# A change to a kernel

A Trainium2 kernel in Tile. Each change is traced through the code before it is run; then its result is given, and at the end why.

## The inputs

From the reference program:

~~~python
D_MODEL = 1024
BATCH = 1
SEQ = 256
DEPTH = 1
HEAD_DIM = 64
SB_HEADS = (D_MODEL // 2) // HEAD_DIM
DIFF_HEADS = (D_MODEL // 2) // (2 * HEAD_DIM)
SB_WIDTH = SB_HEADS * HEAD_DIM
DIFF_WIDTH = DIFF_HEADS * 2 * HEAD_DIM
MIX_WIDTH = SB_WIDTH + DIFF_WIDTH
IN_WIDTH = 3 * MIX_WIDTH
D_FF = -(-8 * D_MODEL // (3 * 256)) * 256
Q_BLOCK = 128
ROPE_THETA = 10000.0
NORM_EPS = 1e-6
SUBLN_EPS = 1e-5
DEPTH_2 = 2
N_Q_HEADS = 8
N_KV_HEADS = 2
Q_PER_KV = N_Q_HEADS // N_KV_HEADS
WINDOW = 128
ATTN_BLOCK = 128
ATTN_Q_WIDTH = N_Q_HEADS * HEAD_DIM
ATTN_KV_WIDTH = N_KV_HEADS * HEAD_DIM
N_RET_HEADS = 8
RET_KEY_DIM = 32
RET_VAL_DIM = 64
RET_CHUNK = 128
RET_QK_WIDTH = N_RET_HEADS * RET_KEY_DIM
RET_V_WIDTH = N_RET_HEADS * RET_VAL_DIM
D_FF_DENSE = 2816
N_EXPERTS = 8
TOP_K = 2
D_FF_EXPERT = 1408
N_DENSE_LAYERS = (DEPTH_2 + 1) // 2
N_MOE_LAYERS = DEPTH_2 // 2
IN_WIDTH_2 = sum(IN_SIZES)
DEEPNORM_ALPHA = (2 * DEPTH_2) ** 0.25
DEEPNORM_BETA = (8 * DEPTH_2) ** -0.25
def setup_inputs(seed=0):
    out = dict(first_inputs(seed))
    for name, value in second_inputs(seed + 1).items():
        if name != "x":
            out[name + "_2"] = value
    return out
def setup_inputs(seed=0):
    import zlib
    import numpy as np
    out = dict(_drawn_inputs(seed))
    spreads = {}
    factors = {'diff_q_norm_g': 4.317,
     'diff_k_norm_g': 5.42,
     'lambda_q1': 55.884,
     'lambda_k2': 2.822,
     'diff_subln_g': 4.792,
     'ffn_norm_g': 4.291,
     'ln_emb_g_2': 2.692,
     'ln_emb_b_2': 2.697,
     'b_gate_2': 52.355,
     'sink_logits_2': 61.75,
     'decay_fwd_2': 21.896,
     'decay_bwd_2': 22.016,
     'w_o_attn_2': 2.729,
     'router_b_2': 52.558}
    for name, (base, spread) in spreads.items():
        noise = np.random.default_rng([zlib.crc32(name.encode()), seed]).standard_normal(out[name].shape)
        drawn = base * np.exp(spread * noise) if base else spread * noise
        out[name] = jnp.asarray(drawn.astype(out[name].dtype))
    for name, factor in factors.items():
        out[name] = (out[name] * factor).astype(out[name].dtype)
    return out
~~~

## The kernel

This version passes the check below. Parts that the changes do not touch are left out, as marked.

~~~python
import math
from contextlib import ExitStack
import numpy as np
import concourse.bass as bass
import concourse.tile as tile
from concourse import mybir
from concourse._compat import with_exitstack
import concourse._compat as _compat
def _warn_once_fixed(msg, *args, **kwargs):
    kwargs.pop("level", None)
_compat.warn_once_per_call_stack = _warn_once_fixed
_compat.log.warn_once_per_call_stack = _warn_once_fixed
try:
    bass.log.warn_once_per_call_stack = _warn_once_fixed
except Exception:
    pass
F32 = mybir.dt.float32
F32R = mybir.dt.float32r
I32 = mybir.dt.int32
AF = mybir.ActivationFunctionType
OP = mybir.AluOpType
AX = mybir.AxisListType
P = 128
S = 256
D = 1024
KD = D // P
DFF = 2816
FFE = 1408
NE = 8
NEG = -1.0e30
ALPHA = 4.0 ** 0.25
RAW_BUFS = 4
PIECES = 6
LAM0 = 0.8 - 0.6 * math.exp(-0.3 * 0)
KEEP = 3 * P
EXP_LN = "natural_log_exp_and_others"
_C = {}
# ... lines 38 to 73 left out
CONSTS = _const_pack()
class Null:
    def __getattr__(self, n):
        return self
    def __call__(self, *a, **k):
        return self
    def __getitem__(self, i):
        return self
    def __enter__(self):
        return self
    def __exit__(self, *a):
        return False
    def __gt__(self, o):
        return self
class Weights:
    def __init__(self, b, plan):
        self.b, self.plan = b, plan
        self.pieces, self.where = [], []
        for i, (name, r0, kt, c0, n, perm, phase) in enumerate(plan or []):
            for k in range(0, kt, 2):
                self.pieces.append((i, k, min(2, kt - k), n, perm))
                self.where.append(phase)
        left = {}
        for i in reversed(range(len(self.where))):
            ph, extra, tail = self.where[i]
            j = left[ph] = left.get(ph, -1) + 1
            self.where[i] = -ph if j < tail else ph if j % (PIECES + extra) < extra else None
        self.raw, self.conv = {}, {}
        self.wide = {}
# ... lines 103 to 109 left out
    def want(self, name, r0, kt, c0, n, perm=False):
        if self.dry:
            self.list.append((name, r0, kt, c0, n, perm, (self.b.nphase, self.b.extra, self.b.tail)))
            return [(min(2, kt - k), Null(), Null()) for k in range(0, kt, 2)]
        out = []
# ... lines 115 to 123 left out
    def done(self, n=1):
        self.done_ += n
    def load(self):
        i = self.nraw
        name, r0, kt, c0, n, _, _ = self.plan[i]
        j = (i - self.x0) % (RAW_BUFS + len(self.b.rawx)) if i >= self.x0 else RAW_BUFS
        raw = self.b.rawx[j]() if j < len(self.b.rawx) else self.b.rawp.tile([P, 4, 512], F32, name="raw")
# ... lines 131 to 138 left out
    def convert(self):
# ... lines 140 to 144 left out
        if self.where[self.nconv] is None:
            hi, lo = self.b.wh.tile([P, 2, 512], F32R, name="wh"), self.b.wl.tile([P, 2, 512], F32R, name="wl")
        elif self.where[self.nconv] < 0:
            assert self.where[self.nconv] == -self.b.nphase
            hi, lo = (self.b.b4([2, 512], "wt", F32R) for _ in range(2))
        else:
            assert self.where[self.nconv] == self.b.nphase
            hi, lo = (self.b.tmp.tile([P, 2, 512], F32R, name="wx", tag="wx", bufs=2 * self.b.extra)
                      for _ in range(2))
        m = n
        if self.plan[i][:4:3] in self.wide:
            rw = self.wide[self.plan[i][:4:3]]
            m += rw.shape[-1] // 2
            r = self.plan[i][1] // P + k
            nc.gpsimd.tensor_copy(hi[:, :kn, n:m], rw[:, r:r + kn, :m - n])
            nc.gpsimd.tensor_copy(lo[:, :kn, n:m], rw[:, r:r + kn, m - n:])
        if perm:
            for j in range(kn):
                s = src[:, j].rearrange("p (g i d) -> p i g d", g=2, i=4)
                h, o = (v[:, j, :n].rearrange("p (i g d) -> p i g d", g=2, i=4) for v in (hi, lo))
                nc.scalar.activation(h, s, AF.Copy)
                nc.vector.tensor_sub(o, s, h)
        else:
            nc.scalar.activation(hi[:, :kn, :n], src, AF.Copy)
            nc.vector.tensor_sub(lo[:, :kn, :n], src, hi[:, :kn, :n])
        self.conv[self.nconv] = (hi[:, :kn, :m], lo[:, :kn, :m])
        self.nconv += 1
        self.left[i] -= 1
# ... lines 173 to 181 left out
        for _ in range(1 if self.nconv > self.used + 1 else 2):
# ... lines 183 to 189 left out
    def ahead(self, n):
        for _ in range(0 if self.dry else n):
            self.convert()
    def free(self):
        w = self.where[self.nconv]
        if w is not None and abs(w) != self.b.nphase:
            return False
        n = sum(self.where[i] == w for i in range(self.lag, self.nconv))
        if self.nconv - self.lag >= self.b.ahead:
            return False
        return n < (PIECES if w is None else self.b.extra if w > 0 else self.b.tail)
class Build:
    def __init__(self, tc, ctx, a, out, stop=None, start=None, plan=None):
        self.tc, self.nc, self.a, self.out = tc, tc.nc, a, out
        self.stop, self.start = stop, start
        pool = lambda name, bufs, **kw: ctx.enter_context(tc.tile_pool(name=name, bufs=bufs, **kw))
# ... lines 206 to 220 left out
    def weight(self, name):
        ap = self.a[name[0]]
        for i in name[1:]:
            if isinstance(i, str):
                if i not in self.regs:
                    t, j = self.place if i[0] == "p" else self.order, int(i[1:])
                    self.regs[i] = self.nc.sync.value_load(t[0:1, j:j + 1], min_val=0, max_val=NE - 1)
                ap = ap[bass.ds(self.regs[i], 1)][0]
            else:
                ap = ap[i]
        return ap
    def phase(self, name, b4, b2, b1, extra=0, ahead=99, rawx=(), tail=0):
        self.rawx, self.W.x0 = rawx, self.W.nraw
        self.nphase += 1
        self.extra, self.tail = extra, tail
        self.ahead = ahead
        if self.tmp is not None:
            self.tmpcm.__exit__(None, None, None)
        self.tmpcm = self.tc.tile_pool(name=name, bufs=1, reuse_waits="tile")
        self.tmp = self.tmpcm.__enter__()
        self.nb = {"b4": b4, "b2": b2, "b1": b1}
    def spawn(self, g, delay=0):
        def late():
            for _ in range(delay):
                yield
            yield from g
        t = late()
        self.threads.append(t)
        return t
    def step(self):
        for t in list(self.threads):
            if next(t, "end") == "end":
                self.threads.remove(t)
    def tick(self, work=1.0):
        self.W.pump()
        self.work += work
        if self.work >= 0.99:
            self.work = 0.0
            self.step()
    def join(self, *ts):
        while any(t in self.threads for t in ts):
            self.tick()
    def join_all(self):
        while self.threads:
            self.tick()
    def _view(self, v, shape):
        if len(shape) == 2:
            v = v.rearrange("p (a b) -> p a b", a=shape[0])
        elif len(shape) == 3:
            v = v.rearrange("p (a b c) -> p a b c", a=shape[0], b=shape[1])
        return v
    def _b(self, shape, name, dt, tag, cap):
        n = 1
        for s in shape:
            n *= s
        assert n <= cap
        t = self.tmp.tile([P, cap], dt, name=name, tag=tag, bufs=self.nb[tag])
        return self._view(t[:, :n], shape)
    def b4(self, shape, name, dt=F32):
        return self._b(shape, name, dt, "b4", 1024)
    def b2(self, shape, name, dt=F32):
        return self._b(shape, name, dt, "b2", 512)
    def b1(self, shape, name, dt=F32):
        return self._b(shape, name, dt, "b1", 256)
    def vtile(self, name):
        return self.act.tile([P, D], F32, name=name, tag="vec", bufs=3)
    def bank(self, shape, name="bank"):
        t = self.ps.tile([P, 512], F32, name=name, tag="bank")
        n = 1
        for s in shape:
            n *= s
        return self._view(t[:, :n], shape)
    def c(self, n, a=0, b=None):
        assert n != "ident"
        s, e = _C[n]
        t, s, e = (self.kept, s + KEEP, e + KEEP) if s < 0 else (self.cpack, s, e)
        return t[:, s + a:e if b is None else s + b]
    def xT_tiles(self, name="xT"):
        h = self.act.tile([P, KD, S], F32R, name=name + "h", tag="xTh", bufs=2)
        l = self.act.tile([P, KD, S], F32R, name=name + "l", tag="xTl", bufs=2)
        return h, l
    def nat_tiles(self, name):
        return [self.act.tile([P, D], F32, name=f"{name}{t}", tag="xnat", bufs=2) for t in range(2)]
    def mm3(self, out, xh, xl, wh, wl, start, stop):
        mm = self.nc.tensor.matmul
        mm(out, xh, wh, start=start, stop=False)
        mm(out, xh, wl, start=False, stop=False)
        mm(out, xl, wh, start=False, stop=stop)
    def nat_unit(self, ps, x, t, k0, piece, start, stop):
        kn, wh, wl = piece
        ts = slice(t * P, (t + 1) * P)
        for k in range(kn):
            self.mm3(ps, x[0][:, k0 + k, ts], x[1][:, k0 + k, ts], wh[:, k], wl[:, k],
                     start and k == 0, stop and k == kn - 1)
# ... lines 315 to 357 left out
    def transposed(self, name, c0, n, x, perm=False, kt=KD):
# ... lines 359 to 377 left out
        return ps
    def split(self, hi, lo, src, scale=None):
        nc = self.nc
        if scale is None:
            nc.scalar.activation(hi, src, AF.Copy)
            nc.vector.tensor_sub(lo, src, hi)
        else:
            nc.scalar.activation(hi, src, AF.Copy, scale=scale)
            nc.vector.scalar_tensor_tensor(lo, src, scale, hi, op0=OP.mult, op1=OP.subtract)
    def to_T(self, x, src, t, k0=0, nk=KD, scale=None, s0=0, late=None):
        ts = slice(t * P, (t + 1) * P)
        for g in range(0, nk, 4):
            n = min(4, nk - g)
            ps = self.bank([n, P], "tp")
            for k in range(n):
                self.nc.tensor.transpose(ps[:, k], src[:, s0 + (g + k) * P:s0 + (g + k + 1) * P], self.ident)
            hi, lo = (v[:, k0 + g:k0 + g + n, ts] for v in x)
            if late is None:
                self.split(hi, lo, ps, scale)
            else:
                self.nc.scalar.activation(hi, ps, AF.Copy)
                late.append(lambda a=(lo, ps, hi): self.nc.vector.tensor_sub(*a))
    def rstd(self, out, ms, eps, n=1):
        nc = self.nc
        nc.gpsimd.tensor_scalar(out, ms, eps, None, op0=OP.add)
        nc.gpsimd.tensor_tensor(out, out, self.mhalf[:, :n], op=OP.pow)
    def vec(self, src, name="vec", eng=None):
        t = self.vtile(name)
        (eng or self.nc.gpsimd).dma_start(t, src[None, :].to_broadcast([P, D]))
        return t
    def bcast(self, src, n, name):
        t = self.small.tile([P, n], F32, name=name, bufs=2)
        self.nc.gpsimd.dma_start(t, src[None, :].to_broadcast([P, n]))
        return t
    def rms_half(self, st, x, hf, dve=False):
        if hf == 0:
            st["ms"] = self.small.tile([P, 2], F32, name="ms")
            st["h"] = self.vtile("h")
        sl = slice(hf * 512, (hf + 1) * 512)
        if dve:
            self.nc.vector.scalar_tensor_tensor(st["h"][:, sl], x[:, sl], 1.0 / 1024.0, x[:, sl], op0=OP.mult,
                                                op1=OP.mult, accum_out=st["ms"][:, hf:hf + 1])
        else:
            self.nc.scalar.activation(st["h"][:, sl], x[:, sl], AF.Square, scale=1.0 / 32.0,
                                      accum_out=st["ms"][:, hf:hf + 1])
    def rms_apply(self, st, x, g):
        nc = self.nc
        ms, h = st["ms"], st["h"]
        rs = self.small.tile([P, 1], F32, name="rs")
        nc.gpsimd.tensor_scalar(rs, ms[:, 0:1], ms[:, 1:2], 1e-6, op0=OP.add, op1=OP.add)
        nc.gpsimd.tensor_tensor(rs, rs, self.mhalf[:, :1], op=OP.pow)
        for i in range(2):
            sl = slice(i * 512, (i + 1) * 512)
            nc.vector.scalar_tensor_tensor(h[:, sl], x[:, sl], rs, g[i] if isinstance(g, list) else g[:, sl],
                                           op0=OP.mult, op1=OP.mult)
        return h
    def ln_half(self, st, x, hf):
        if hf == 0:
            st["st"] = self.small.tile([P, 2, 6], F32, name="lnst")
        self.nc.vector.bn_stats(st["st"][:, hf], x[:, hf * 512:(hf + 1) * 512])
    def ln_apply(self, st, x, g, b):
        nc = self.nc
        mv = self.small.tile([P, 2], F32, name="lnmv")
        nc.vector.bn_aggr(mv, st["st"])
        rs = self.small.tile([P, 1], F32, name="rs")
        self.rstd(rs, mv[:, 1:2], 1e-5)
        for i in range(2):
            sl = slice(i * 512, (i + 1) * 512)
            nc.vector.scalar_tensor_tensor(x[:, sl], x[:, sl], mv[:, 0:1], g[:, sl], op0=OP.subtract, op1=OP.mult)
            nc.vector.scalar_tensor_tensor(x[:, sl], x[:, sl], rs, b[:, sl], op0=OP.mult, op1=OP.add)
    def residual(self, x, scale, ln):
        vecs, st = [], [{}, {}]
        def finish(t, hf=None, ps=None):
            if t is None:
                if ln:
                    vecs.extend(self.vec(v) for v in ln)
                return
            if hf is None:
                if ln:
                    self.ln_apply(st[t], x[t], *vecs)
                return
            sl = slice(hf * 512, (hf + 1) * 512)
            if scale == 1.0:
                self.nc.vector.tensor_add(x[t][:, sl], x[t][:, sl], ps)
            else:
                self.nc.vector.scalar_tensor_tensor(x[t][:, sl], x[t][:, sl], scale, ps, op0=OP.mult, op1=OP.add)
            if ln:
                self.ln_half(st[t], x[t], hf)
        return finish
    def transition(self, gen, acc, finish, T):
        W = self.W
# ... lines 469 to 483 left out
    def setup(self):
# ... lines 485 to 487 left out
        self.ident = self.const.tile([P, P], F32, name="ident")
# ... lines 489 to 503 left out
        self.mhalf = self.const.tile([P, 8], F32, name="mhalf")
        nc.vector.memset(self.mhalf, -0.5)
        self.nones = self.const.tile([P, P], F32, name="nones")
        nc.vector.memset(self.nones, -1.0)
        self.kept = self.const.tile([P, KEEP], F32, name="kept")
        n = P + KEEP
        self.cpack = self.const.tile([P, max(CONSTS.shape[1] - n, 2048)], F32, name="cpack")
        split = _C["cos0"][0]
        nc.sync.dma_start(self.cpack[:, split:CONSTS.shape[1] - n], a["consts"][:, n + split:])
        def rest():
            nc.sync.dma_start(self.cpack[:, :split], a["consts"][:, n:n + split])
            nc.sync.dma_start(self.kept, a["consts"][:, P:n])
# ... lines 516 to 541 left out
    def accs(self):
        return [[self.bank([512], "acc") for _ in range(2)] for _ in range(2)]
    def swiglu_dense(self, xT, T, w1, w3, w2, finish, nextT):
        nc = self.nc
        self.phase("ffn" + w1[0], 4, 4, 0, 4)
        acc = hT = None
        chunks = [(0, 512), (512, 512), (1024, 256)] + [(c, 512) for c in range(1280, DFF, 512)]
        for i, (c0, n) in enumerate(chunks):
# ... lines 550 to 554 left out
            if i == 1:
                hT = self.b4([4, S], "hTh", F32R), self.b4([4, S], "hTl", F32R)
                for t in range(2):
                    self.to_T(hT, h[t], t, 0, 4)
# ... lines 559 to 562 left out
            if i:
                new = self.b4([4, S], "hTh", F32R), self.b4([4, S], "hTl", F32R)
                for j, r in enumerate(h):
                    self.split(*(v[:, 2 * j:2 * j + 2] for v in new), r)
# ... lines 567 to 573 left out
    def rotary(self):
# ... lines 575 to 581 left out
        for i, (nm, sc) in enumerate((("q", 0.125), ("k", 1.0))):
# ... lines 583 to 585 left out
            for t in range(2):
                A, B = (tab[:, 4 * i + 2 * t + j].rearrange("p (a b) -> p a b", a=2) for j in range(2))
# ... lines 588 to 592 left out
    def lam(self, out, lv):
        nc = self.nc
        lj = lv[:, 4]
        ls = self.small.tile([1, 2], F32, name="ls", bufs=1)
# ... lines 597 to 599 left out
        le = self.small.tile([1, 2], F32, name="le", bufs=1)
        nc.scalar.activation(le, ls, AF.Exp)
        nl1 = self.small.tile([1, 1], F32, name="nl1", bufs=1)
# ... lines 603 to 608 left out
    def block1(self):
        nc, a = self.nc, self.a
        x = self.x
        self.phase("attn", 9, 12, 0, tail=1)
        rotary = self.rotary()
        next(rotary)
# ... lines 615 to 635 left out
        def between():
            self.to_T(xT, h[1], 1)
            self.rest()
        self.W.budget = 0
        dq = self.natural(w, 1536, 512, xT, between=between, pieces=True)
        for nm in "qk":
            dT[nm] = self.b4([4, S], "d" + nm + "T")
        tq = [self.spawn(self.diff_rope(dq[t], rot["q", t], dT["q"], t), t) for t in range(2)]
        nlam = self.small.tile([P, 1], F32, name="nlam", bufs=1)
# ... lines 645 to 647 left out
        tk = [self.spawn(self.diff_rope(dk[t], rot["k", t], dT["k"], t), t) for t in range(2)]
        qT, kT = self.b4([4, S], "sqT"), self.b4([4, S], "skT")
        def value(dst, c0, name):
            ps = self.natural(w, c0, 512, xT)
            for t in range(2):
                dst.append(self.b2([512], name))
            nc.vector.tensor_copy(dst[0], ps[0])
            nc.scalar.activation(dst[1], ps[1], AF.Copy)
        mixT = self.xT_tiles("mixT")
        vd, vs = [], []
        td = [self.spawn(self.diff(t, dT, vd, nlam, gs, mixT, tk + tq + [tl]), 1 + 4 * t) for t in range(2)]
        ts = []
        for i in range(2):
            for dst, c0, sc in ((qT, 0, 0.125), (kT, 512, 1.0)):
                ps = self.transposed(w, c0 + 256 * i, 256, xT)
                nc.scalar.activation(dst[:, 2 * i:2 * i + 2], ps[0], AF.Copy, scale=sc)
            ts += [self.spawn(self.stick(2 * i + j, qT, kT, vs, mixT), 1 + 2 * j) for j in range(2)]
        value(vs, 1024, "sv")
        value(vd, 2560, "dv")
        self.join(*ts)
        wo = ("w_o", 0)
        acc = self.accs()
        for _ in self.down(wo, acc, 0, 512, [v[:, 0:4] for v in mixT], True, False):
            pass
        self.join(*td)
        g2 = self.vec(a["ffn_norm_g"][0])
        st, h2 = [{}, {}], {}
        xT2 = self.xT_tiles()
        def finish(t, hf=None, ps=None):
            if hf is None:
                h2[t] = self.rms_apply(st[t], x[t], g2)
                return
            sl = slice(hf * 512, (hf + 1) * 512)
            nc.vector.tensor_add(x[t][:, sl], x[t][:, sl], ps)
            self.rms_half(st[t], x[t], hf)
        T = lambda t, late=None: self.to_T(xT2, h2[t], t, late=late)
        self.transition(self.down(wo, acc, 512, 512, [v[:, 4:8] for v in mixT], False, True), acc, finish, T)
        if self.stop == "b1":
            ln = None
            nextT = None
        else:
            ln = [a[f"ln_emb_{v}_2"] for v in "gb"]
            self.nextx(x)
            nextT = self.nextT
        self.swiglu_dense(xT2, T, ("w_gate", 0), ("w_up", 0), ("w_down", 0), self.residual(x, 1.0, ln), nextT)
    def nextx(self, x):
        cell = []
        def T(t, late=None):
            if not cell:
                cell.append(self.xT_tiles())
                self.xT = cell[0]
            self.to_T(cell[0], x[t], t, late=late)
        self.nextT = T
    def diff_rope(self, ps, rot, dst, t):
        nc = self.nc
        A, B = rot
        sq = self.b2([512], "dsq")
        nc.scalar.activation(sq, ps, AF.Square, scale=0.125)
        ms = self.small.tile([P, 8], F32, name="dms")
        nc.vector.tensor_reduce(ms, sq.rearrange("p (g d) -> p g d", g=8), axis=AX.X, op=OP.add)
        rs = self.small.tile([P, 8], F32, name="drs")
        self.rstd(rs, ms, 1e-6, 8)
        yield
        n = self.b2([8, 2, 32], "dn")
        nc.vector.tensor_mul(n, ps.rearrange("p (g a d) -> p g a d", g=8, a=2),
                             rs[:, :, None, None].to_broadcast([P, 8, 2, 32]))
        o = self.b2([8, 2, 32], "drot")
        t2 = self.b2([8, 2, 32], "dt2")
        nc.vector.tensor_mul(o, n, A[:, None].to_broadcast([P, 8, 2, 32]))
        for i in range(2):
            nc.gpsimd.tensor_mul(t2[:, :, i], n[:, :, 1 - i], B[:, None, i].to_broadcast([P, 8, 32]))
        yield
        nc.vector.tensor_add(o, o, t2)
        o = o.rearrange("p g a d -> p (g a d)")
        yield
        yield
        tp = self.bank([4, P], "tp")
        for h in range(4):
            nc.tensor.transpose(tp[:, h], o[:, h * P:(h + 1) * P], self.ident)
        nc.scalar.activation(dst[:, :, t * P:(t + 1) * P], tp, AF.Copy)
    def stick(self, i, qT, kT, vs, mixT):
        nc = self.nc
        mm = nc.tensor.matmul
        bias = self.cpack[:, _C["sbias"][0]:_C["sbias"][0] + 384]
        zm = self.b4([2, 384], "zm")
        for r in range(2):
            rows = slice(r * 64, (r + 1) * 64)
            z = self.bank([384], "z")
            mm(z[:, 0:256], kT[rows, i, 0:P], qT[rows, i, :], start=True, stop=True)
            mm(z[:, 256:384], kT[rows, i, P:S], qT[rows, i, P:S], start=True, stop=True)
            nc.vector.tensor_add(zm[:, r], z, bias)
        yield
        ab = self.b4([2, 384], "zab")
        nc.scalar.activation(ab, zm, AF.Abs)
        nc.scalar.activation(ab, ab, AF.Exp, scale=-1.0)
        nc.scalar.activation(ab, ab, AF.Ln, bias=1.0)
        yield
        sp = ab
        nc.vector.scalar_tensor_tensor(sp, zm, 0.0, ab, op0=OP.max, op1=OP.add)
        yield
        for r in range(2):
            cu = self.bank([384], "cu")
            mm(cu, self.c("ntri"), sp[:, r], start=True, stop=False)
            mm(cu[:, P:S], self.nones, sp[:, r, 256:384], start=False, stop=True)
            nc.vector.tensor_add(zm[:, r], zm[:, r], cu)
        yield
        nc.scalar.activation(zm, zm, AF.Exp)
        yield
        while len(vs) < 2:
            yield
        yield
        o = self.bank([S], "o")
        for r in range(2):
            hc = slice((2 * i + r) * 64, (2 * i + r + 1) * 64)
            oo = o[r * 64:(r + 1) * 64]
            mm(oo, vs[0][:, hc], zm[:, r, 0:256], start=True, stop=False)
            mm(oo[:, P:S], vs[1][:, hc], zm[:, r, 256:384], start=False, stop=True)
        self.split(mixT[0][:, i], mixT[1][:, i], o)
    def diff(self, t, dT, vd, nlam, gs, mixT, before):
        nc = self.nc
        while any(b in self.threads for b in before):
            yield
        for _ in range(3 * t):
            yield
        mm = nc.tensor.matmul
        qT, kT = dT["q"], dT["k"]
        z0 = _C["dzero"][0]
        ke = (t + 1) * P
        nh = 512 // ke
        bias = self.cpack[:, z0 + P - t * P:z0 + 2 * P]
        E, M = [], []
        for c in range(2):
            rows = slice(c * 64, (c + 1) * 64)
            e = self.b2([4, ke], "de") if t == 0 else self.b4([4, ke], "de")
            m = self.small.tile([P, 4], F32, name="dm")
            for h0 in range(0, 4, nh):
                s = self.bank([nh, ke], "ds")
                for h in range(nh):
                    mm(s[:, h], qT[rows, h0 + h, t * P:(t + 1) * P], kT[rows, h0 + h, 0:ke],
                       start=True, stop=True)
                nc.vector.tensor_add(e[:, h0:h0 + nh], s, bias[:, None].to_broadcast([P, nh, ke]))
            nc.vector.tensor_reduce(m, e, axis=AX.X, op=OP.max, negate=True)
            yield
            l = self.small.tile([P, 4], F32, name="dl")
            for h in range(4):
                nc.scalar.activation(e[:, h], e[:, h], AF.Exp, bias=m[:, h:h + 1], accum_out=l[:, h:h + 1])
            r = self.small.tile([P, 4], F32, name="dr")
            nc.vector.reciprocal(r, l)
            if c == 1:
                nc.vector.tensor_scalar(r, r, nlam, None, op0=OP.mult)
            E.append(e)
            M.append(r)
        yield
        for h in range(4):
            nc.vector.tensor_scalar(E[1][:, h], E[1][:, h], M[1][:, h:h + 1], None, op0=OP.mult)
            nc.vector.scalar_tensor_tensor(E[0][:, h], E[0][:, h], M[0][:, h:h + 1], E[1][:, h],
                                           op0=OP.mult, op1=OP.add)
        yield
        aT = []
        for kt in range(t + 1):
            tp = self.bank([4, P], "tp")
            for h in range(4):
                nc.tensor.transpose(tp[:, h], E[0][:, h, kt * P:(kt + 1) * P], self.ident)
            at = self.b2([4, P], "daT")
            nc.scalar.activation(at, tp, AF.Copy)
            aT.append(at)
        yield
        while len(vd) < 2:
            yield
        o = self.bank([4, P], "do")
        for h in range(4):
            for kt in range(t + 1):
                mm(o[:, h], aT[kt][:, h], vd[kt][:, h * P:(h + 1) * P], start=(kt == 0 and h == 0),
                   stop=(kt == t), skip_group_check=True)
        sq = self.b2([4, P], "dsq")
        nc.scalar.activation(sq, o, AF.Square, scale=128.0 ** -0.5)
        ms = self.small.tile([P, 4], F32, name="oms")
        nc.vector.tensor_reduce(ms, sq, axis=AX.X, op=OP.add)
        rs = self.small.tile([P, 4], F32, name="ors")
        self.rstd(rs, ms, 1e-5, 4)
        yield
        n = self.b2([4, P], "dn")
        nc.vector.tensor_mul(n, o, rs[:, :, None].to_broadcast([P, 4, P]))
        nc.vector.tensor_mul(n, n, gs[:, None].to_broadcast([P, 4, P]))
        yield
        self.to_T(mixT, n.rearrange("p a b -> p (a b)"), t, 4, 4)
    def log_sigmoid(self, x, shape, name):
        nc = self.nc
        e = self.small.tile(shape, F32, name=name + "e")
        nc.scalar.activation(e, x, AF.Abs)
        nc.scalar.activation(e, e, AF.Exp, scale=-1.0)
        nc.scalar.activation(e, e, AF.Ln, bias=1.0)
        lg = self.small.tile(shape, F32, name=name)
        nc.vector.scalar_tensor_tensor(lg, x, 0.0, e, op0=OP.min, op1=OP.subtract)
        return lg
    def decays(self, l):
        lgs = []
        for nm in ("decay_bwd_2", "decay_fwd_2"):
            x = self.bcast(self.a[nm][l], 8, nm[:9])
            lg = self.log_sigmoid(x, [P, 8], "lg" + nm[6])
            self.nc.vector.tensor_scalar(lg, lg, -1.0e-29, None, op0=OP.min)
            lgs.append(lg)
            yield
        self.lgs = lgs
    def mixer(self, l, xT, T, finish, nextT):
        nc, a = self.nc, self.a
        self.phase(f"mixer{l}", 6, 16, 4, tail=1)
        nc.scalar.preload_act_table_set(EXP_LN)
        self.silu_done = False
        w = ("w_in_2", l)
        yT = self.xT_tiles("yT")
        tD = self.spawn(self.decays(l), 1)
        if l == 1:
            self.route_setup()
        sink = self.bcast(a["sink_logits_2"][l], 8, "sink")
        rv = []
        ps = self.natural(w, 1280, 512, xT, between=lambda: T(1))
        for t in range(2):
            pv = ps[t].rearrange("p (h d) -> p h d", h=8)
            mu = self.small.tile([P, 8], F32, name="rvmu")
            nc.vector.tensor_reduce(mu, pv, axis=AX.X, op=OP.add)
            nc.vector.tensor_scalar(mu, mu, -1.0 / 64.0, None, op0=OP.mult)
            v = self.b2([8, 64], "rv")
            nc.vector.tensor_add(v, pv, mu[:, :, None].to_broadcast([P, 8, 64]))
            rv.append(v)
        aq = [self.b4([4, S], "aq", F32R) for _ in range(3)]
        ps = self.transposed(w, 0, 512, xT, perm=True)
        up, dn = slice(0, 64), slice(64, P)
        for j in range(2):
            sl = slice(2 * j, 2 * j + 2)
            self.split(aq[0][up, sl], aq[2][up, sl], ps[j][up], 0.125)
            self.split(aq[2][dn, sl], aq[1][dn, sl], ps[j][dn], 0.125)
        self.beside(aq[0][dn], aq[2][up])
        self.beside(aq[1][up], aq[2][dn])
        ps = self.transposed(w, 512, 512, xT)
        ak = [self.b2([2, S], "ak", F32R) for _ in range(2)]
        for g, r, o in ((0, up, dn), (1, dn, up)):
            self.split(ak[0][r, g], ak[1][r, g], ps[0][r, 0])
            for v in ak:
                self.beside(v[o, g], v[r, g])
        akv = self.b2([S], "av")
        nc.vector.tensor_copy(akv, ps[0][:, 1])
        rq = self.pairs(ps[1], 1.0, True)
        ps = self.transposed(w, 1024, 256, xT)
        tw = [self.spawn(self.windowed(t, aq, ak, sink, yT), 1 + 2 * t) for t in range(2)]
        rk = self.pairs(ps[0], 32.0 ** -0.5, False)
        tp = self.bank([2, P], "tp")
        for t in range(2):
            nc.tensor.transpose(tp[:, t], akv[:, t * P:(t + 1) * P], self.ident)
        self.av = akv.rearrange("p (a b) -> p a b", a=2)
        nc.scalar.activation(self.av, tp, AF.Copy)
        gate, sg = {}, {}
        bg = self.small.tile([P, 16], F32, name="bg")
        row = self.vtile("bgrow")[:16, :P]
        nc.sync.dma_start(row, a["b_gate_2"][l].rearrange("(j p) -> j p", p=P))
        def merge_gate(j):
            if j == 0:
                tp = self.bank([16], "tp")
                nc.tensor.transpose(tp, row, self.ident[:16, :16])
                nc.vector.tensor_copy(bg, tp)
            ps = self.transposed(w, 2816 + 512 * j, 512, xT)
            gate[j] = self.b4([4, S], "gate")
            for i in range(2):
                c = 4 * j + 2 * i
                nc.vector.tensor_add(gate[j][:, 2 * i:2 * i + 2], ps[i],
                                     bg[:, c:c + 2, None].to_broadcast([P, 2, S]))
        def ret_gate(i):
            d = "fb"[i]
            ps = self.natural(w, 1792 + 512 * i, 512, xT)
            for t in range(2):
                sg[d, t] = self.b2([512], "sg" + d)
                nc.scalar.activation(sg[d, t], ps[t], AF.Copy)
        self.heads = 0
        ret_gate(0)
        tr = self.spawn(self.retention(tD, rq, rk, rv, sg, yT), 1)
        merge_gate(0)
        merge_gate(1)
        ret_gate(1)
        self.join(*tw)
        while self.heads < 8:
            self.tick()
        for d in "fb":
            for t in range(2):
                nc.scalar.activation(sg[d, t], sg[d, t], AF.Silu)
        self.silu_done = True
        def gated(j, name, y):
            nc.scalar.activation(gate[j], gate[j], AF.Tanh, scale=0.5)
            ps = self.transposed((name, l), j % 2 * 512, 512, y, kt=4)
            for i in range(2):
                g = gate[j][:, 2 * i:2 * i + 2]
                nc.vector.scalar_tensor_tensor(g, g, 1.0, ps[i], op0=OP.add, op1=OP.mult)
        merge_gate(2)
        for hf in range(2):
            gated(hf, "w_o_attn_2", [v[:, 0:4] for v in yT])
        merge_gate(3)
        self.join(tr)
        mT = self.xT_tiles("mT")
        for hf in range(2):
            gated(2 + hf, "w_o_ret_2", [v[:, 4:8] for v in yT])
            for i in range(2):
                g, r = (v[:, 2 * i:2 * i + 2] for v in (gate[hf], gate[2 + hf]))
                nc.vector.tensor_add(g, g, r)
                sl = slice(4 * hf + 2 * i, 4 * hf + 2 * i + 2)
                self.split(mT[0][:, sl], mT[1][:, sl], g, 0.5)
        acc = self.accs()
        for _ in self.down(("w_out_2", l), acc, 0, 512, [v[:, 0:4] for v in mT], True, False):
            pass
        finish(None)
        self.transition(self.down(("w_out_2", l), acc, 512, 512, [v[:, 4:8] for v in mT], False, True),
                        acc, finish, nextT)
    def beside(self, dst, src):
        self.nc.sync.dma_start(dst.bitcast(F32), src.bitcast(F32))
    def pairs(self, ps, scale, twice):
        nc = self.nc
        hi, lo = ([self.b2([2, S], "rp", F32R) for _ in range(n)] for n in (2, 1 + twice))
        nc.scalar.activation(hi[0], ps, AF.Copy, scale=scale)
        nc.scalar.activation(hi[1], hi[0], AF.Copy)
        nc.vector.scalar_tensor_tensor(lo[0], ps, scale, hi[0], op0=OP.mult, op1=OP.subtract)
        if twice:
            nc.vector.tensor_copy(lo[1], lo[0])
        for h in range(4):
            own, other = (slice(32 * i, 32 * i + 32) for i in (h, h ^ 1))
            if twice:
                for v in (hi, lo):
                    self.beside(v[h % 2][other], v[h % 2][own])
            else:
                self.beside(hi[h % 2][other], lo[0][own])
        return [hi, lo] if twice else hi
    def windowed(self, t, aq, ak, sink, yT):
        nc = self.nc
        mm = nc.tensor.matmul
        dist = self.c("adist", P - t * P, P - t * P + S)
        ts = slice(t * P, (t + 1) * P)
        e = []
        m = self.small.tile([P, 8], F32, name="wm")
        for g in range(2):
            e.append(self.b4([4, S], "we"))
            for i0 in range(0, 4, 2):
                s = self.bank([2, S], "ws")
                for i in range(2):
                    for j in range(2):
                        mm(s[:, i], aq[g][:, i0 + i, ts], ak[j][:, g], start=(j == 0), stop=(j == 1))
                for i in range(2):
                    slope = 2.0 ** (-8.0 * (4 * g + i0 + i + 1) / 8.0)
                    nc.vector.scalar_tensor_tensor(e[g][:, i0 + i], dist, -slope, s[:, i],
                                                   op0=OP.mult, op1=OP.add)
                yield
            nc.vector.tensor_reduce(m[:, 4 * g:4 * g + 4], e[g], axis=AX.X, op=OP.max)
        nc.vector.tensor_max(m, m, sink)
        ds = self.small.tile([P, 8], F32, name="wds")
        nc.vector.tensor_sub(ds, sink, m)
        nm = self.small.tile([P, 8], F32, name="wnm")
        nc.vector.tensor_scalar(nm, m, -1.0, None, op0=OP.mult)
        yield
        l = self.small.tile([P, 8], F32, name="wl_")
        nc.scalar.activation(ds, ds, AF.Exp)
        for h in range(8):
            eh = e[h // 4][:, h % 4]
            nc.scalar.activation(eh, eh, AF.Exp, bias=nm[:, h:h + 1], accum_out=l[:, h:h + 1])
            if h == 3:
                yield
        yield
        nc.vector.tensor_add(l, l, ds)
        r = self.small.tile([P, 8], F32, name="wr")
        nc.vector.reciprocal(r, l)
        for h in range(8):
            eh = e[h // 4][:, h % 4]
            nc.vector.tensor_scalar(eh, eh, r[:, h:h + 1], None, op0=OP.mult)
        yield
        yield
        prev = None
        def values(i, pT):
            o = self.bank([P], "wo")
            for r in range(2):
                g = (2 * i + r) // 4
                for kt in range(2):
                    mm(o[r * 64:(r + 1) * 64], self.av[:, kt, g * 64:(g + 1) * 64], pT[:, r, kt],
                       start=(kt == 0), stop=(kt == 1))
            self.split(yT[0][:, i, ts], yT[1][:, i, ts], o)
        for i in range(4):
            tp = self.bank([2, 2, P], "tp")
            for r in range(2):
                h = 2 * i + r
                for kt in range(2):
                    nc.tensor.transpose(tp[:, r, kt], e[h // 4][:, h % 4, kt * P:(kt + 1) * P], self.ident)
            pT = self.b2([2, 2, P], "wpT")
            nc.scalar.activation(pT, tp, AF.Copy)
            if prev:
                values(*prev)
            prev = (i, pT)
            if i < 3:
                yield
        yield
        values(*prev)
    def retention(self, tD, rq, rk, rv, sg, yT):
        nc = self.nc
        mm = nc.tensor.matmul
        while tD in self.threads:
            yield
        tails = []
        for hg in range(2):
            y = [self.bank([2, 4, 64], "ry") for _ in range(2)]
            prev = None
            def values(h4, A, B):
                h = hg * 4 + h4
                v0, v1 = rv[0][:, h], rv[1][:, h]
                k = dict(skip_group_check=True)
                mm(y[0][:, 0, h4], A[:, 2], v0, start=h4 == 0, stop=True, **k)
                mm(y[1][:, 0, h4], A[:, 3], v0, start=h4 == 0, stop=False, **k)
                mm(y[1][:, 0, h4], B[:, 0], v1, start=False, stop=True, **k)
                mm(y[0][:, 1, h4], B[:, 1], v0, start=False, stop=False, **k)
                mm(y[0][:, 1, h4], A[:, 0], v1, start=False, stop=True, **k)
                mm(y[1][:, 1, h4], A[:, 1], v1, start=False, stop=True, **k)
            for h4 in range(4):
                h = hg * 4 + h4
                pair = slice(h4 // 2 * 64, h4 // 2 * 64 + 64)
                T = self.b2([2, S], "rT")
                for i, d in enumerate("bf"):
                    nc.scalar.activation(T[:, i], self.c("dist_" + d), AF.Exp, scale=self.lgs[i][:, h:h + 1])
                z = self.bank([2, S], "rz")
                for i in range(2):
                    ks = slice((1 - i) * P, (2 - i) * P)
                    for j in range(2):
                        mm(z[:, i], rk[h4 % 2][pair, hg, ks], rq[j][h4 % 2][pair, hg], start=(j == 0), stop=(j == 1))
                A, B = self.b2([4, P], "rA"), self.b1([2, P], "rB")
                z, T = (v.rearrange("p a b -> p (a b)") for v in (z, T))
                nc.vector.tensor_mul(A.rearrange("p a b -> p (a b)"), z, T)
                nc.vector.tensor_mul(B[:, 0], z[:, P:S], T[:, S:S + P])
                nc.vector.tensor_mul(B[:, 1], z[:, S:S + P], T[:, P:S])
                self.heads += 1
                if prev:
                    values(*prev)
                prev = (h4, A, B)
                yield
            values(*prev)
            tails.append(self.spawn(self.ret_tail(hg, y, sg, yT), 1))
        while any(t in self.threads for t in tails):
            yield
    def ret_tail(self, hg, y, sg, yT):
        nc = self.nc
        ns = []
        for t in range(2):
            sq = self.b2([8, 64], "rsq")
            yv = y[t].rearrange("p a b d -> p (a b) d")
            nc.scalar.activation(sq, yv, AF.Square, scale=0.125)
            ms = self.small.tile([P, 8], F32, name="rms_")
            nc.vector.tensor_reduce(ms, sq, axis=AX.X, op=OP.add)
            rs = self.small.tile([P, 8], F32, name="rrs")
            self.rstd(rs, ms, 1e-5, 8)
            ns.append((yv, rs))
        yield
        for t in range(2):
            yv, rs = ns[t]
            n = self.b2([8, 64], "rn")
            nc.vector.tensor_mul(n, yv, rs[:, :, None].to_broadcast([P, 8, 64]))
            ns[t] = n
        yield
        while not self.silu_done:
            yield
        res = []
        sl = slice(hg * 256, (hg + 1) * 256)
        for t in range(2):
            nf = ns[t].rearrange("p (a b) d -> p a (b d)", a=2)
            for i, d in enumerate("fb"):
                nc.vector.tensor_mul(nf[:, i], nf[:, i], sg[d, t][:, sl])
            res.append(self.b1([256], "rres"))
            nc.vector.tensor_add(res[t], nf[:, 0], nf[:, 1])
        yield
        yield
        yield
        for t in range(2):
            self.to_T(yT, res[t], t, 4 + 2 * hg, 2)
    def route_setup(self):
        nc, a = self.nc, self.a
        rw, self.rw = (self.small.tile([P, KD, n * NE], d, name="rw", tag=f"rw{n}", bufs=1)
                       for n, d in ((1, F32), (2, F32R)))
        nc.gpsimd.dma_start(rw, a["router_w_2"][0].rearrange("(k p) e -> p k e", p=P))
        self.split(self.rw[:, :, :NE], self.rw[:, :, NE:], rw)
        self.W.wide[("moe_w1_2", 0, 0), 0] = self.rw
        self.rb = self.bcast(a["router_b_2"][0], NE, "rb")
        r = self.small.tile([P, 32, NE], F32, name="route", bufs=1)
        self.gate, self.rank, self.sel = r[:, 0:2], r[:, 2:4], r[:, 4:6]
        self.rt = r
        self.top = [None, None]
    def route_top(self, t, ps):
        nc = self.nc
        iota8 = self.c("iota")[:, :NE]
        lg, v, fx, o1, o2, e = (self.rt[:, 6 + 6 * t + i] for i in range(6))
        nc.scalar.activation(lg, ps, AF.Copy)
        nc.vector.tensor_add(lg, lg, self.rb)
        nc.vector.max(v, lg)
        ix = self.small.tile([P, 8], mybir.dt.uint32, name="topi")
        nc.vector.max_index(ix, v, lg)
        nc.vector.tensor_copy(fx, ix)
        nc.vector.tensor_scalar(o1, iota8, fx[:, 0:1], None, op0=OP.is_equal)
        nc.vector.tensor_scalar(o2, iota8, fx[:, 1:2], None, op0=OP.is_equal)
        nc.vector.tensor_add(self.sel[:, t], o1, o2)
        nc.gpsimd.tensor_sub(e[:, 0:1], v[:, 1:2], v[:, 0:1])
        self.top[t] = (v, o1, o2, e)
    def route_gate(self, t):
        nc = self.nc
        v, o1, o2, e = self.top[t]
        nc.scalar.activation(e[:, 1:2], e[:, 0:1], AF.Tanh, scale=0.5)
        for i, o in ((0, o1), (1, o2)):
            nc.gpsimd.tensor_scalar(e[:, 2 + i:3 + i], e[:, 1:2], i - 0.5, 0.5, op0=OP.mult, op1=OP.add)
            nc.gpsimd.tensor_scalar(o, o, e[:, 2 + i:3 + i], None, op0=OP.mult)
        nc.gpsimd.tensor_add(self.gate[:, t], o1, o2)
    def route_rank(self):
        nc = self.nc
        mm = nc.tensor.matmul
        sel = self.sel
        rp = self.bank([3, NE], "rk")
        k = dict(skip_group_check=True)
        before, ones = self.c("before"), self.c("ones")
        mm(rp[:, 0], before, sel[:, 0], start=True, stop=True, **k)
        mm(rp[:, 1], ones, sel[:, 0], start=False, stop=False, **k)
        mm(rp[:, 1], before, sel[:, 1], start=False, stop=True, **k)
        mm(rp[:, 2], ones, sel[:, 0], start=False, stop=False, **k)
        mm(rp[:, 2], ones, sel[:, 1], start=False, stop=True, **k)
        nc.vector.scalar_tensor_tensor(self.rank, rp[:, 0:2], 1.0, sel, op0=OP.add, op1=OP.mult)
        nc.vector.tensor_scalar(self.rank, self.rank, -1.0, None, op0=OP.add)
        nc.vector.tensor_copy(self.rt[:, 18], rp[:, 2])
    def route_places(self):
        nc = self.nc
        gp = nc.gpsimd
        iota8 = self.c("iota")[:, :NE]
        keep = lambda shape, name, dt=F32: self.small.tile(shape, dt, name=name, bufs=1)
# ... lines 1175 to 1231 left out
    def xn_split(self, t, x):
        h, lo = self.b4([D], "xnh", F32R), self.b4([D], "xnl", F32R)
        self.split(h, lo, x)
        self.xn.append((h, lo))
    def gate_parts(self, gate, n, name):
        g = self.small.tile([P, 2, n, 2], F32R, name=name, bufs=1)
        self.split(g[:, :, :, 0], g[:, :, :, 1], gate)
        return g
    def slots(self, cols):
        Pm = self.b2([2, 2, P], "Pm", F32R)
        for i, (rank, gate) in enumerate(cols):
            for t in range(2):
                self.nc.vector.tensor_scalar(Pm[:, t, i], self.c("iota"), rank[t], None, op0=OP.is_equal)
        return Pm
    def gather(self, cols, out, Pm=None, gates=None):
# ... lines 1247 to 1274 left out
        PT = self.b2([2, S], "PT", F32R)
        g = self.small.tile([P, 2], F32, name="gslot", bufs=3)
# ... lines 1277 to 1297 left out
        def cols(n, i):
            return min(n // P - 2 * i, 2)
# ... lines 1300 to 1365 left out
        def rows(acc, i):
            yh, yl = self.b2([512], "yh", F32R), self.b2([512], "yl", F32R)
            g = blks[i][3]
            nc.scalar.activation(yh, acc[i], AF.Copy, scale=g)
            nc.vector.scalar_tensor_tensor(yl, acc[i], g, yh, op0=OP.mult, op1=OP.subtract)
            ys.append((yh, yl))
# ... lines 1372 to 1386 left out
            def mul(ps):
                for v, r in zip(ps, h):
                    nc.vector.tensor_mul(r, v, r)
# ... lines 1390 to 1402 left out
    def combine(self, t, hf, blks, ys, comb, first, last):
        if first:
            comb[t][hf] = self.bank([512], "comb")
        for i, (_, _, PT, _) in enumerate(blks):
            for j, part in enumerate(ys[len(blks) * hf + i]):
                self.nc.tensor.matmul(comb[t][hf], PT[:, t * P:(t + 1) * P], part,
                                      start=(first and i == 0 and j == 0),
                                      stop=(last and i == len(blks) - 1 and j == 1), skip_group_check=True)
    def moe(self, x, xT, T):
        nc, a = self.nc, self.a
        self.phase("moe", 4, 18, 0, ahead=5, rawx=[
            lambda: self.tmp.tile([P, 4, 512], F32, name="rawx", tag="rawx", bufs=1),
# ... lines 1415 to 1423 left out
        def gates():
            return columns(self.rank, self.gate_parts(self.gate, NE, "gateh"), range(2))
        def route():
            self.route_rank()
            Pm.append(self.slots(columns(self.rank, self.rank, range(2))))
            self.xn_split(1, x[1])
            for t in range(2):
                self.route_gate(t)
            self.W.budget = None
            yield
            yield from self.gather(columns(self.rank, self.rank, range(2)), got, Pm[0], gates)
            self.spawn(self.route_places())
        def between():
            self.route_top(0, g[0][:, n0:])
            T(1)
            self.xn_split(0, x[0])
# ... lines 1440 to 1456 left out
        def hT0():
            n = n0 // P
            hT = (self.b2([n, P], "hTh", F32R), self.b2([n, P], "hTl", F32R))
            ps = self.bank([n, P], "hg")
            for k in range(n):
                for t in range(2):
                    for i, part in enumerate(parts[t]):
                        nc.tensor.matmul(ps[:, k], part[:, k * P:(k + 1) * P], Pm[0][:, t, 0],
                                         start=(k == 0 and t == 0 and i == 0), stop=(t == 1 and i == 1),
                                         skip_group_check=True)
            self.split(*hT, ps)
            return hT
# ... lines 1469 to 1471 left out
        def add(t, hf, scale):
            sl = slice(hf * 512, (hf + 1) * 512)
            if scale == 1.0:
                nc.vector.tensor_add(x[t][:, sl], x[t][:, sl], comb[t][hf])
            else:
                nc.vector.scalar_tensor_tensor(x[t][:, sl], x[t][:, sl], scale, comb[t][hf],
                                               op0=OP.mult, op1=OP.add)
# ... lines 1479 to 1527 left out
    def block2(self):
        nc, a = self.nc, self.a
        x = self.x
        ln = lambda n, l: [a[f"{n}_{v}_2"][l] for v in "gb"]
        if self.start:
            self.nextx(x)
            if self.start == "b1":
                vecs = [self.vec(a[f"ln_emb_{v}_2"]) for v in "gb"]
                for t in range(2):
                    st = {}
                    for i in range(2):
                        self.ln_half(st, x[t], i)
                    self.ln_apply(st, x[t], *vecs)
            self.nextT(0)
        for l in range(2):
            if self.start == "mid1":
                if l == 0:
                    continue
            else:
                T, xT = self.nextT, self.xT
                stop = self.stop == f"mid{l}"
                self.nextx(x)
                self.mixer(l, xT, T, self.residual(x, ALPHA, ln("ln1", l)), None if stop else self.nextT)
                if stop:
                    return
            T, xT = self.nextT, self.xT
            if l == 0:
                stop = self.stop == f"out{l}"
                self.nextx(x)
                self.swiglu_dense(xT, T, ("ffn_w1_2", 0), ("ffn_w3_2", 0), ("ffn_w2_2", 0),
                                  self.residual(x, ALPHA, ln("ln2", l)), None if stop else self.nextT)
                if stop:
                    return
            else:
                if self.start == "mid1":
                    self.route_setup()
                self.moe(x, xT, T)
    def store(self):
        for t in range(2):
            for hf in range(2):
                sl = slice(hf * 512, (hf + 1) * 512)
                self.nc.sync.dma_start(self.out[0, t * P:(t + 1) * P, sl], self.x[t][:, sl])
        self.tmpcm.__exit__(None, None, None)
    def run(self):
        self.setup()
        if not self.start:
            self.block1()
        if self.stop != "b1":
            self.block2()
        self.store()
class Immediate:
    def __init__(self, b):
        self.b = b
    def want(self, name, r0, kt, c0, n):
        w = Weights(self.b, [(name, r0, kt, c0, n, False, (0, 0, 0))])
        w.ap = self.b.weight
        w.x0 = len(w.plan)
        return w.want(name, r0, kt, c0, n)
    def done(self):
        pass
def weight_plan(**kw):
    n = Null()
    b = Build(n, n, n, n, **kw)
    b.run()
    return b.W.list
@with_exitstack
def program(ctx, tc, a, out, **kw):
    Build(tc, ctx, a, out, plan=weight_plan(**kw), **kw).run()
_INS = ["x", "attn_norm_g", "w_in", "diff_q_norm_g", "diff_k_norm_g", "lambda_q1", "lambda_k1", "lambda_q2",
# ... lines 1597 to 1600 left out
def kernel(**inputs):
# ... lines 1602 to 1605 left out
    for name in _INS + ["consts"]:
        v = CONSTS if name == "consts" else np.ascontiguousarray(inputs[name])
        arrays[f"in_{name}"] = v
        args[name] = nc.dram_tensor(f"in_{name}", v.shape, mybir.dt.from_np(v.dtype), kind="ExternalInput").ap()
    out = nc.dram_tensor("out_0", (1, S, D), F32, kind="ExternalOutput").ap()
# ... lines 1611 to 1615 left out
~~~

## The check

Each version is built for the chip and then run in the instruction-level simulator with its race detector on. The run must end, and the outputs must be finite and agree with the reference within bounds. A version can fail by a data race, a semaphore race, a deadlock, NaN or inf, wrong values, a read of memory that it has not written, or a refusal by the build. The simulator fills memory that was never written with NaN and refuses most reads of bytes that still belong to an earlier tile. Tile gives a tile its slot at its first write; tiles of one tag take their slots in the order in which the code first writes them, while other ready work may be reordered; a deadlock over slots is found when the kernel is built.

## Change 1, to the kernel above

~~~diff
--- before.py
+++ after.py
@@ -851,7 +851,7 @@
         self.lgs = lgs
     def mixer(self, l, xT, T, finish, nextT):
         nc, a = self.nc, self.a
-        self.phase(f"mixer{l}", 6, 16, 4, tail=1)
+        self.phase(f"mixer{l}", 10, 9, 2, tail=2)
         nc.scalar.preload_act_table_set(EXP_LN)
         self.silu_done = False
         w = ("w_in_2", l)
@@ -959,7 +959,10 @@
         self.nc.sync.dma_start(dst.bitcast(F32), src.bitcast(F32))
     def pairs(self, ps, scale, twice):
         nc = self.nc
-        hi, lo = ([self.b2([2, S], "rp", F32R) for _ in range(n)] for n in (2, 1 + twice))
+        hi = self.b4([2, 2 * S], "rp", F32R)
+        lo = self.b4([2, 2 * S], "rp", F32R) if twice else [self.b2([2 * S], "rp", F32R)]
+        hi, lo = ([v[i].rearrange("p (a b) -> p a b", a=2) for i in range(n)]
+                  for v, n in ((hi, 2), (lo, 1 + twice)))
         nc.scalar.activation(hi[0], ps, AF.Copy, scale=scale)
         nc.scalar.activation(hi[1], hi[0], AF.Copy)
         nc.vector.scalar_tensor_tensor(lo[0], ps, scale, hi[0], op0=OP.mult, op1=OP.subtract)
~~~

### Trace

1. The diff, hunk by hunk.
   - Hunk 1, `self.phase(f"mixer{l}", 10, 9, 2, tail=2)`: tag b4 goes from 6 to 10 slots, b2 from 16 to 9, b1 from 4 to 2. `tail` goes from 1 to 2, so two pieces per phase are converted into "wt" tiles, which are b4 tiles.
   - Hunk 2, `pairs`: `hi` becomes one b4 tile with two halves. `lo` becomes one b4 tile when `twice`, else a list holding one b2 tile. A comprehension then takes `v[i]` and views it as `"p (a b) -> p a b"` with a=2.

2. Space. Caps are 1024, 512 and 256 fp32, which is 4, 2 and 1 KiB per partition. Before: 24 + 32 + 4 = 60 KiB. After: 40 + 18 + 2 = 60 KiB. The sum is unchanged.

3. Do the requested shapes fit their caps? `self.b4([2, 2 * S], "rp", F32R)` is 2 × 512 = 1024, equal to the b4 cap. `self.b2([2 * S], ...)` is 512, equal to the b2 cap. `assert n <= cap` holds for both.

4. What is `v[i]` in the comprehension? `_b` ends with `self._view(t[:, :n], shape)`, and `_view` for two dims does `v.rearrange("p (a b) -> p a b", a=shape[0])`. So `hi` is an access pattern of shape [128, 2, 512], partitions first. The loop is `for v, n in ((hi, 2), (lo, 1 + twice))`, so on its first trip v is that access pattern itself, not a list.

5. Indexing of an access pattern starts at dim 0. The kernel relies on this in `weight`, where `ap = ap[i]` drops the leading dim, and everywhere a half is meant it writes the partition slice first, as in `zm[:, r]` or `e[:, h]`. So `v[0]` is partition 0 alone, shape [2, 512], and `v[1]` is partition 1 alone. Neither is half 0 or half 1 over 128 partitions.

6. Trip by trip, for `rq = self.pairs(ps[1], 1.0, True)`. hi[0]: [2, 512] under `"p (a b) -> p a b"` reads 2 as p and 512 as (2, 256), giving [2, 2, 256]. hi[1] and both lo entries come out the same. The rearrange accepts the two-dimensional input, so it need not complain there.

7. The first use is `nc.scalar.activation(hi[0], ps, AF.Copy, scale=scale)`. The inner lines of `transposed` are left out, but its results are used elsewhere as 128-partition operands: `ps[0][:, 1]` is copied to an `akv` of [128, 256], and `ps[j][up]` is sliced to 64 rows. So the input is [128, 2, 256], 65536 elements, against an output of [2, 2, 256], 1024 elements. The operand shapes disagree. The output's leading dim is also the half index, a step inside a partition row, where the Trainium skill's SBUF page says a compute operand takes its partitions from dim 0 alone, stepping exactly one row.

8. Could later lines rescue this? `self.beside(v[h % 2][other], v[h % 2][own])` slices 32-row groups, for h=1 rows 32 to 64, out of a leading dim of size 2. For the `rk` call, `lo` is a real list, so `v[0]` there is the [128, 512] tile and views correctly. Its `hi` is again the bare access pattern and has the same fault.

9. Does the fault escape the dry planning pass? In `weight_plan` every tile is a `Null`, whose `__getitem__` and `rearrange` return itself, so the plan is made without complaint. The real `Build` then traces `mixer` for l=0 and meets step 7.

10. Would slots otherwise hold? In b2, while the heads run, `rv` takes 2, the `f` pair of `sg` 2 and `av` 1, leaving 4 for `rT`, `rA` and other tiles such as `wpT`. The preceding head's `values` do not use the current head's T or A, so they may run ahead of these and free their own A. In `ret_tail`, the first group's `rn` pair comes after the eighth head's T and A: the tail is spawned one step into the second group and spends a step on its delay and another on `rsq`. This looks tight but not plainly cyclic; tick rates and the bank count lie partly in omitted lines.

11. The tail: four gates plus four "wt" tiles make 8 of 10 b4 slots after `join(tr)`, when `rq` and `rk` have been read for the last time. That closes for b4.

12. Weighing. The indexing fault of steps 4 to 7 is met while instructions are traced, before any scheduling, and on every schedule. The slot pressure of step 10 is only a possibility and would come afterwards. The forecast is a refusal by the build at the first `activation` in `pairs`, for operands whose shapes do not match. Were shapes not checked there, a slice or access outside the tile would be the next candidate.

Verdict before the run: the build refuses it (chance of passing: 4 in 100).

### Result

The version was refused by the build.

~~~text
AssertionError: activation partition size mismatch: AP[0] has 2 partitions, AP[1] has 128 partitions
  line 1579, in run: self.block2()
  line 1553, in block2: self.mixer(l, xT, T, self.residual(x, ALPHA, ln("ln1", l)), None if stop else self.nextT)
  line 890, in mixer: rq = self.pairs(ps[1], 1.0, True)
  line 966, in pairs: nc.scalar.activation(hi[0], ps, AF.Copy, scale=scale)
~~~

## Trying a fix

Steps 4 to 7 found this: the 2 partitions of AP[0] are `hi[0]`, taken by `v[i]` out of the partition dimension, and the 128 of AP[1] are `ps`. The repair must select the half as `v[:, i]`, and give the single `lo` the same leading dimensions.

~~~diff
--- before.py
+++ after.py
@@ -961,6 +961,6 @@
         nc = self.nc
         hi = self.b4([2, 2 * S], "rp", F32R)
-        lo = self.b4([2, 2 * S], "rp", F32R) if twice else [self.b2([2 * S], "rp", F32R)]
-        hi, lo = ([v[i].rearrange("p (a b) -> p a b", a=2) for i in range(n)]
+        lo = self.b4([2, 2 * S], "rp", F32R) if twice else self.b2([1, 2 * S], "rp", F32R)
+        hi, lo = ([v[:, i].rearrange("p (a b) -> p a b", a=2) for i in range(n)]
                   for v, n in ((hi, 2), (lo, 1 + twice)))
         nc.scalar.activation(hi[0], ps, AF.Copy, scale=scale)
~~~

Every half becomes [128, 2, 256], matching `ps`, and the later row slices stay inside it. The pools keep their 60 KiB. The hidden risk is slots: while the heads run, `rv`, `av` and the `f` pair of `sg` leave four of nine b2 slots for `rT`, `rA` and other tiles such as `wpT`, and it is safer if `rn` follows the eighth head because `rres` queues behind `rB` in b1. The delays appear to give that order, while the b4 peak fits ten, so a pass is likely. Chance of passing: 79 in 100.

The patched version passed the check.

The run confirms the repair: the halves match `ps`, and the build, the simulator and the comparison with the reference pass with the change's 10, 9 and 2 slots and `tail=2`; it was not run on a chip. The patch cures the fault and gives up nothing of the change. The forecast's slot order rested partly on left-out lines. The pass bears out that no slot deadlock arose, but not each reason given for it.

## Why change 1 failed

The rule that decides the case is that both operands of the activation must cover equally many partitions, which the message states. That dim 0 of an access pattern holds the partitions comes from the Trainium skill's SBUF page. Before the change, `pairs` built Python lists of separate tiles, so an index such as `hi[0]` picked a whole tile with all its partitions out of the list and did not index into an access pattern.

On a chip. The build refuses this version, so no program exists and nothing reaches a chip.

The trace in hindsight. The forecast was right. Steps 4 to 7 decided it, down to the partition counts and the `rq` call, and step 9 rightly explained why the dry pass is silent. Step 2's 60 KiB on both sides recounts correctly.

Step 7 rested on the left-out `transposed` for the input's shape; the message confirms its 128 partitions. Step 10 leaned on omitted lines and was left open by the first build, which stopped before scheduling. The patched version keeps 9 b2 slots and 2 b1 slots and passes, so the pressure that step 10 called tight does not end in a deadlock. Step 11's count for b4 agrees with that pass too.

To carry over. When a change replaces a list of tiles by one tile that is indexed in halves, check that the index leaves the partition dimension in place, `v[:, ...]` and not `v[i]`, and follow the resulting shape to its first instruction.
